# A change to a kernel

A Trainium2 kernel in raw Bass. Each change is traced through the code before it is run; then its result is given, and at the end why.

## The inputs

From the reference program:

~~~python
D_MODEL = 1024
BATCH = 1
SEQ = 256
DEPTH = 1
CHUNK = 64
D_MIX = 2 * D_MODEL
SSD_WIDTH = D_MIX // 2
SSD_HEAD_DIM = 64
SSD_HEADS = SSD_WIDTH // SSD_HEAD_DIM
SSD_GROUPS = 2
SSD_HPG = SSD_HEADS // SSD_GROUPS
SSD_STATE = 128
SSD_CONV = 4
SSD_CONV_CH = SSD_WIDTH + 2 * SSD_GROUPS * SSD_STATE
SC_WIDTH = D_MIX - SSD_WIDTH
SC_GROUP_DIM = 64
SC_GROUPS = SC_WIDTH // SC_GROUP_DIM
SC_CONV = 3
IN_COLS = SSD_WIDTH + SSD_CONV_CH + SSD_HEADS + 3 * SC_WIDTH
N_EXPERT_GROUPS = 4
EXPERTS_PER_GROUP = 8
N_EXPERTS = N_EXPERT_GROUPS * EXPERTS_PER_GROUP
TOP_K_IN_GROUP = 2
D_FF_EXPERT = D_MODEL // 2
EXPERT_BLOCK = 128
EPS = 1e-6
DEPTH_2 = 4
N_MIXERS = 3
N_FOX_LAYERS = (DEPTH_2 + 2) // 3
N_GLA_LAYERS = (DEPTH_2 + 1) // 3
N_GDN_LAYERS = DEPTH_2 // 3
RMS_EPS = 1e-6
FOX_HEADS = 8
FOX_HEAD_DIM = D_MODEL // FOX_HEADS
FOX_WIDTH = FOX_HEADS * FOX_HEAD_DIM
FOX_BLOCK = 128
FOX_FGATE_BIAS = 3.0
FOX_IN_DIM = 4 * FOX_WIDTH + FOX_HEADS
GLA_HEADS = 4
GLA_RANK = 16
def setup_inputs(seed=0):
    out = dict(first_inputs(seed))
    for name, value in second_inputs(seed + 1).items():
        if name != "x":
            out[name + "_2"] = value
    return out
def setup_inputs(seed=0):
    import zlib
    import numpy as np
    out = dict(_drawn_inputs(seed))
    spreads = {}
    factors = {'fox_q_gain_2': 8.0, 'fox_k_gain_2': 8.0, 'gla_o_gain_2': 4.555, 'gdn_o_gain_2': 5.685}
    for name, (base, spread) in spreads.items():
        noise = np.random.default_rng([zlib.crc32(name.encode()), seed]).standard_normal(out[name].shape)
        drawn = base * np.exp(spread * noise) if base else spread * noise
        out[name] = jnp.asarray(drawn.astype(out[name].dtype))
    for name, factor in factors.items():
        out[name] = (out[name] * factor).astype(out[name].dtype)
    return out
~~~

## The kernel

This version passes the check below. Parts that the changes do not touch are left out, as marked.

~~~python
from contextlib import ExitStack
import concourse.bass as bass
from concourse import mybir
F32 = mybir.dt.float32
F32R = mybir.dt.float32r
I32 = mybir.dt.int32
ALU = mybir.AluOpType
ACT = mybir.ActivationFunctionType
AX = mybir.AxisListType
P = 128
T = 256
NT = T // P
D = 1024
KD = D // P
BLK = 512
# ... lines 16 to 19 left out
UNITS = 4
UNIT = SLOT // UNITS
PARTS = 3
SSD_H, SSD_N = 16, 128
SSD_W, SSD_XBC = 1024, 1536
FOX_H = 8
# ... lines 26 to 29 left out
QUAD = 4
CAP = P // QUAD
# ... lines 32 to 41 left out
VCOL = {}
for _tab, _start in ((VEC_A, 0), (VEC_B, P)):
    for _name, _n in _tab:
        VCOL[_name] = _start
        _start += _n
LAYERS = ["ssd", "fox0", "gla", "gdn", "fox1"]
KINDS = {"ssd": ["channels"] * 11,
         "fox0": ["channels"] * 4 + ["tokens"] * 2 + ["channels"] * 2,
         "gla": ["channels"] * 2 + ["tokens"] * 2 + ["channels"] * 2,
# ... lines 51 to 60 stand in the diff
    UNIT_BASE[_l] = _n
    UNIT_BASE[_l + "_out"] = _n + UNITS * PROJ_BLOCKS[_l]
# ... lines 63 to 65 left out
RING_BASE, _n = {}, 0
for _l in LAYERS:
# ... lines 68 to 74 left out
ROWN = {}
_n = 0
for _name, _tiles in (("sc", 8), ("ssd", 8), ("fox0", 16), ("gla", 8), ("gdn_qk", 8), ("gdn_o", 8), ("fox1", 16)):
    ROWN[_name] = (len(ROWN), _n, _tiles)
# ... lines 79 to 91 stand in the diff
GDN_TANH_AFTER = (4, 6, 8, 10)
X_BEFORE = {"moe": 4, "fox0": 6, "gla": 10, "gdn": 14, "fox1": 18, "end": 22}
# ... lines 94 to 97 left out
SQ_BEFORE, _n = {}, 0
for _name in SQS:
    SQ_BEFORE[_name] = _n
    _n += 4 if _name in HALVED else 2
def build(nc, x_in, norm_mix, w_in, ssd_conv_w, ssd_conv_b, dt_bias, a_log, d_skip, ssd_norm, sc_conv_w,
# ... lines 103 to 106 left out
    with ctx:
# ... lines 108 to 115 left out
        hnT_h, hnT_l = sb("hnT_h", [P, KD, T], F32R), sb("hnT_l", [P, KD, T], F32R)
        w_h, w_l = sb("w_h", [P, PARTS, UNIT], F32R), sb("w_l", [P, PARTS, UNIT], F32R)
        cm = sb("cm", [P, 44, T])
        vtm = sb("vtm", [P, NT, D])
        sq = sb("sq", [P, 2, 4, T])
        onehot = sb("onehot", [P, 32])
        colsel64 = sb("colsel64", [P, 8, 16])
        ident = sb("ident", [P, P])
        ones = sb("ones", [P, P])
        qgain = sb("qgain", [P, 1])
# ... lines 126 to 129 left out
        negmask = sb("negmask", [P, 2, P])
        iota_i = sb("iota_i", [P, CAP], I32)
        iota = sb("iota", [P, CAP])
        vec = sb("vec", [P, 2 * P])
# ... lines 134 to 144 left out
        heads = sb("heads", [P, 3, 2 * 16])
        rows = sb("rows", [16, 4, T])
        fall = sb("fall", [P, T])
        tok = sb("tok", [P, 8, 16])
        count_i = sb("count_i", [1, 1], I32)
        bank = [ctx.enter_context(nc.psum_tensor(f"bank{i}", [P, 512], F32)) for i in range(8)]
        cmf = cm[:].rearrange("p a b -> p (a b)")
        hnTf = hnT[:].rearrange("p a b -> p (a b)")
        def tiles(a, n, inner=T):
            return cmf[:, a * T:(a + n) * T].rearrange("p (n i) -> p n i", i=inner)
        def b2(i):
            return bank[i][:].rearrange("p (a b) -> p a b", b=T)
        def b4(i):
            return bank[i][:].rearrange("p (a b) -> p a b", b=P)
        s = {n: sem(n) for n in (
# ... lines 160 to 168 left out
            "row_arg", "qk_ready", "row_ln", "row_ready", "row_turned", "col_ready",
            "ssd_conv_done", "ssd_xt_done", "ssd_xt_used", "ssd_g_done", "ssd_bc", "ssd_seg", "ssd_exp",
# ... lines 171 to 177 stand in the diff
            "gdn_xt", "gdn_xtc", "gdn_kt", "gdn_ktc", "gdn_bc", "gdn_arg", "gdn_exp", "gdn_x", "gdn_turned", "gdn_q_ready",
# ... lines 179 to 184 left out
        def column(r, R):
            return onehot[:, 15 - r:15 - r + R]
        def row_of(r, R, n=P):
            return ident[0:R, r:r + 1].to_broadcast([R, n])
# ... lines 189 to 208 left out
        N_EARLY, N_LATE = 8, 7 + NG
# ... lines 210 to 216 stand in the diff
        gla_states = (tiles(16, 4, GLA_DV), tiles(28, 4, GLA_DV))
        sqf = sq[:].rearrange("p a b c -> p (a b c)")
# ... lines 219 to 244 left out
        def part(x, u, width):
            return x[:, u % PARTS, :].rearrange("p (c n) -> p c n", n=width)
# ... lines 247 to 341 left out
            def link(ins):
                n[0] += 1
                ins.then_inc(s["pool_chain"], 1)
                pool.wait_ge(s["pool_chain"], n[0])
# ... lines 346 to 370 left out
        def _(act):
            n_link = [0]
            def link(ins):
                n_link[0] += 1
                ins.then_inc(s["act_chain"], 1)
                act.wait_ge(s["act_chain"], n_link[0])
# ... lines 377 to 399 left out
            def high(end):
                for u in range(n_high[0], end):
                    n, w, width = unit_of(u)
                    act.wait_ge(ready[n % SLOTS], slot_value(n))
                    if u >= PARTS:
                        act.wait_ge(s["unit_done"], u - PARTS + 1)
                    af(part(w_h, u, width), w, ACT.Copy).then_inc(s["high_ready"], 1)
                n_high[0] = max(n_high[0], end)
# ... lines 408 to 422 left out
            def out_high(name, pair, src, n=1):
                k = 2 * (pair % 4)
                if pair >= 4:
                    act.wait_ge(s["unit_done"], UNIT_BASE[name + "_out"] + UNITS + pair % 4 + 1)
                af(hnT_h[:, k:k + 2 * n, :], src, ACT.Copy).then_inc(s["out_high"], n)
            def norm_copies(u, col, split=True):
                for b in (0, 2):
                    act.wait_ge(s["turned"], 4 * u + b + 1)
                    for j in (0, 1):
                        i = af(hnT[:, 2 * b + j, :], b2(4 if b and not split else 6)[:, j, :], ACT.Copy,
                               scale=vec[:, col + 2 * b + j:col + 2 * b + j + 1])
# ... lines 434 to 437 left out
            def copy_bank(layer, b, dst, scale=1.0):
                g = PROJ_BASE[layer] + b
                done = bank_units(layer, b)
                high(min(done + PARTS, UNIT_BASE[layer + "_out"] + PARTS))
                act.wait_ge(s["unit_done"], done)
                af(dst, bank[g % 4][:], ACT.Copy, scale=scale).then_inc(s["proj_copied"], 1)
            def own_copies(layer, banks):
                act.wait_ge(s["proj_copied"], PROJ_BASE[layer] + banks)
            def squares(name, k, src):
                _, before, _ = ROWN[name]
                g = before // 4 + k
# ... lines 449 to 455 stand in the diff
                       ACT.Tanh).then_inc(s["z_tanh"], 1)
            def softplus_row(k, src, dst, parts):
                act.wait_ge(s["row_arg"], k)
                link(af(dst[0:parts], src[0:parts], ACT.Exp, scale=-1.0))
                af(dst[0:parts], dst[0:parts], ACT.Ln, bias=1.0).then_inc(s["row_ln"], 1)
# ... lines 461 to 493 left out
            for k in range(2):
# ... lines 495 to 501 stand in the diff
            af(tok[:, 4, :], tok[:, 4, :], ACT.Exp).then_inc(s["ssd_dte"], 1)
# ... lines 503 to 521 left out
                out_high("ssd", 4 + b, tiles(8 + 2 * b, 2))
# ... lines 523 to 554 left out
            def fox(occ, li, name):
# ... lines 556 to 559 left out
                for b in range(8):
                    copy_bank(name, b, cmf[:, 2 * b * T:(2 * b + 2) * T])
                    if b % 2:
                        own_copies(name, b + 1)
# ... lines 564 to 591 stand in the diff
                norm_copies(NORMS.index("gla"), VCOL["norm_w"] + 8)
                for b in range(4):
                    copy_bank("gla", b, cmf[:, 2 * b * T:(2 * b + 2) * T])
                    if b == 2:
                        act.wait_ge(s["gla_arg"], 1)
                        link(af(tf(20, 4), tf(20, 4), ACT.Exp, scale=-1.0))
                        af(tf(20, 4), tf(20, 4), ACT.Ln, bias=1.0).then_inc(s["gla_ln"], 1)
                for b in range(4):
                    copy_bank("gla", 4 + b, vtm[:, b % 2, (b // 2) * BLK:(b // 2 + 1) * BLK])
                    if b:
                        act.wait_ge(s["gla_dec"], 1)
                        dst, src, scale = ((20, 16, 1.0), (24, 16, -1.0), (28, 28, 1.0))[b - 1]
                        af(tf(dst, 4), tf(src, 4), ACT.Exp, scale=scale / 16).then_inc(s["gla_exp"], 1)
# ... lines 605 to 621 stand in the diff
                layer_start("gdn")
                norm_copies(NORMS.index("gdn"), VCOL["norm_w"] + 16)
                softplus_row(SOFT_USE["gdn"], rows[:, 1, :], rows[:, 2, :], 8)
                act.wait_ge(s["gdn_row_free"], 1)
                af(rows[0:8, 0], bank[5][0:8, T:2 * T], ACT.Exp, scale=-1.0).then_inc(s["gdn_beta_exp"], 1)
                for b in range(12):
                    copy_bank("gdn", b, tf(2 * b, 2), 0.5 if b >= 8 else 1.0)
                    if b in GDN_TANH_AFTER:
                        k = GDN_TANH_AFTER.index(b)
                        act.wait_ge(s["lin_ready"], 3 + k + 1)
                        af(vtm[:, 1, :], vtm[:, 0, :], ACT.Tanh).then_inc(s["tanh_ready"], 1)
                        if 1 <= k <= 2:
# ... lines 634 to 640 stand in the diff
                    for hf in (0, 1):
# ... lines 642 to 645 left out
                        af(g_d[hf], g_d[hf], ACT.Exp, scale=-1.0).then_inc(s["gdn_exp"], 1)
                    for hf in (0, 1):
                        act.wait_ge(s["gdn_turned"], 2 * c + hf + 1)
                        af(g_Q[hf], bank[g_banks[hf][3]][:], ACT.Copy).then_inc(s["gdn_q_ready"], 1)
                    for j in range(5):
                        for hf in (0, 1):
# ... lines 652 to 654 left out
                            af(g_Q[hf], bank[g_banks[hf][3]][:], ACT.Copy).then_inc(s["gdn_q_ready"], 1)
# ... lines 656 to 667 stand in the diff
            gla()
# ... lines 669 to 671 left out
        def _(dve):
            v = nc.vector
            n_link = [0]
            def link(ins):
                n_link[0] += 1
                ins.then_inc(s["dve_chain"], 1)
                dve.wait_ge(s["dve_chain"], n_link[0])
# ... lines 679 to 708 left out
            def low(end):
                for u in range(n_low[0], end):
                    _, w, width = unit_of(u)
                    dve.wait_ge(s["high_ready"], u + 1)
                    v.tensor_tensor(part(w_l, u, width), w, part(w_h, u, width).bitcast(F32),
                                    ALU.subtract).then_inc(s["low_ready"], 1)
                n_low[0] = max(n_low[0], end)
# ... lines 716 to 719 left out
            def out_low(name, pair, src, n=1):
                k = 2 * (pair % 4)
                dve.wait_ge(s["out_high"], PAIR_BASE[name] + pair + n)
                v.tensor_tensor(hnT_l[:, k:k + 2 * n, :], src, hnT_h[:, k:k + 2 * n, :].bitcast(F32),
                                ALU.subtract).then_inc(s["out_low"], n)
# ... lines 725 to 757 left out
            def row_roots(name, R, scale):
                r, before, n = ROWN[name]
                dve.wait_ge(s["sq_summed"], (before + n) // 4)
                n = NT * R
                link(v.tensor_scalar(heads[:, 0, 0:n], bank[SUM_BANK][:, 0:n], scale, EPS, ALU.mult, ALU.add))
                inverse_root(heads[:, 1, 0:n], heads[:, 0, 0:n], heads[:, 2, 0:n], (s["rownorm_ready"], r + 1))
# ... lines 764 to 770 stand in the diff
                    dve.wait_ge(s["spread_done"], g + 1)
                    for j in (0, 1):
                        i = 2 * b + j
                        x = use(i, b2(6 + g % 2)[:, (i // share) % 2, :])
                    x.then_inc(s["spread_used"], 1)
                    if split and b:
# ... lines 777 to 783 stand in the diff
                for k in range(4):
                    n, t = k // 2, k % 2
                    if k == 2 and following:
                        dve.wait_ge(s["ss_ready"], SQ_BEFORE[following] + 2)
                        link(v.tensor_scalar(ss[:, 10:12], ss[:, 8:10], 1.0 / D, EPS, ALU.mult, ALU.add))
                    low(min(done + UNITS * (n + 1) + PARTS, done + 2 * UNITS))
# ... lines 790 to 796 stand in the diff
                    v.scalar_tensor_tensor(out=z, in0=sq[:, b].rearrange("p a b -> p (a b)"), scalar=1.0, in1=z,
                                           op0=ALU.add, op1=ALU.mult).then_inc(s["z_ready"], 1)
                dve.wait_ge(s["z_ready"], 2 * li + 2)
# ... lines 800 to 889 left out
            v.tensor_tensor(tok[:, 4, :], bank[3][:, 2 * P:2 * P + 16], tok[:, 0, :], ALU.subtract).then_inc(s["ssd_dte_arg"], 1)
# ... lines 891 to 893 left out
            link(x)
# ... lines 895 to 901 stand in the diff
# ... lines 902 to 1050 left out
            dve.wait_ge(s["x_ready"], X_BEFORE["fox0"])
            def fox(occ, li, name):
                norm(name, VCOL["norm_w"] + 8 * (0 if occ == 0 else 3))
                low(UNIT_BASE[name] + PARTS)
                dve.wait_ge(s["small_done"], li + 1)
                softplus_args(SOFT_USE[name], FOX_H, bank[5][0:FOX_H, 0:T], cols[0:FOX_H, 2 + occ:3 + occ], -1.0)
# ... lines 1057 to 1108 stand in the diff
                return ones[0:R, 0:1].to_broadcast([R, n])
            def gla():
# ... lines 1111 to 1113 left out
                v.tensor_copy(rows[0:16, 0], bank[5][0:16, 0:T]).then_inc(s["gla_low"], 1)
# ... lines 1115 to 1137 left out
                dve.wait_ge(s["proj_copied"], PROJ_BASE["gla"] + 4)
                v.scalar_tensor_tensor(out=tf(0, 4), in0=tf(0, 4), scalar=float(GLA_DK) ** -0.5, in1=tf(20, 4),
                                       op0=ALU.mult, op1=ALU.mult)
# ... lines 1141 to 1147 stand in the diff
                    x = v.tensor_tensor(tiles(24 + 2 * k, 2, P), b4(k), upper64[:].unsqueeze(1).to_broadcast([P, 4, P]),
                                        ALU.mult)
                x.then_inc(s["gla_atc"], 1)
                for c in range(3):
                    state, before = gla_states[c % 2], gla_states[(c + 1) % 2]
# ... lines 1153 to 1175 left out
            def gdn():
# ... lines 1177 to 1188 left out
                v.reciprocal(rows[0:8, 0], rows[0:8, 0]).then_inc(s["row_ready"], 1)
                def gdn_conv(k):
                    copied("gdn", 2 * k + 2)
# ... lines 1192 to 1198 stand in the diff
                v.tensor_copy(tok[:, 5, 0:8], tok[:, 1, 0:8])
# ... lines 1200 to 1205 left out
                def qk_out(i, spread):
                    return v.scalar_tensor_tensor(out=cm[:, i, :], in0=spread, scalar=float(P) ** -0.5 if i < 4 else 1.0,
# ... lines 1208 to 1214 stand in the diff
                    v.tensor_tensor(vtm[:, c, hf * BLK:(hf + 1) * BLK].rearrange("p (h d) -> p h d", h=4), b4(k % 2),
# ... lines 1216 to 1297 left out
        def _(pe):
# ... lines 1299 to 1325 left out
            def products(dst, stationary, moving, start, stop):
                (sh, sl), (mh, ml) = stationary, moving
# ... lines 1328 to 1333 stand in the diff
                    for m in range(UNITS):
                        u, g = UNIT_BASE[name] + UNITS * i + m, PROJ_BASE[name] + 2 * i
                        if m == 0 and g >= 4:
                            pe.wait_ge(s["proj_copied"], g - 3)
                        if m == (2 if kind == "channels" else 0) and g >= 4:
                            pe.wait_ge(s["proj_copied"], g - 2)
                        pe.wait_ge(s["low_ready"], u + 1)
                        if kind == "channels":
                            wh, wl = part(w_h, u, P), part(w_l, u, P)
# ... lines 1343 to 1345 left out
                        else:
                            wh, wl = part(w_h, u, BLK), part(w_l, u, BLK)
# ... lines 1348 to 1353 left out
            def sum_squares(name, R, pick, batches=None):
                _, before, n = ROWN[name]
                for i in range(n):
                    if batches is not None and i // 4 not in batches:
                        continue
                    g = (before + i) // 4
                    if i % 4 == 0:
                        pe.wait_ge(s["sq_ready"], g + 1)
                    for t in range(NT):
                        x = mm(bank[SUM_BANK][:, t * R:(t + 1) * R], sq[:, g % 2, i % 4, t * P:(t + 1) * P], pick(i),
# ... lines 1364 to 1373 stand in the diff
                    for j in (0, 1):
                        picked = pick(2 * b + j)
                        m = P // len(picked)
                        for i, head in enumerate(picked):
                            for t in range(NT):
                                a = t * R + head
# ... lines 1380 to 1391 stand in the diff
                            pe.wait_ge(s["low_ready"], u + 1)
                            wh, wl = part(w_h, u, BLK), part(w_l, u, BLK)
                            for t in range(NT):
                                for j in (0, 1):
                                    k, tt = 2 * m + j, slice(t * P, (t + 1) * P)
                                    x = products(bank[t + 2 * n][:], (hnT_h[:, k, tt], hnT_l[:, k, tt]),
                                                 (wh[:, j, :], wl[:, j, :]), g == 0 and k == 0,
                                                 g == OUT_GROUPS[name] - 1 and k == KD - 1)
                            x.then_inc(s["unit_done"], 1)
# ... lines 1401 to 1554 left out
            with pe.If(passes > 1):
                with pe.Fori(1, passes) as p:
                    gather(p * (NQ + 1), p * NQ + 1)
                    def ov_slot(q, j):
                        pe.wait_ge(ov_ready, (p - 1) * (32 * NQ * MOE_STEPS) + q * (32 * MOE_STEPS) + 32 * (j + 1))
# ... lines 1560 to 1567 stand in the diff
            def fox(occ, li, name):
                norm(name)
                normed(name)
# ... lines 1571 to 1615 stand in the diff
                small(bank[5][0:16, 0:T], w_low)
# ... lines 1617 to 1663 left out
            def gdn():
                norm("gdn")
                normed("gdn")
                small(bank[5][0:8, 0:T], w_ab[:, :, 0:8], last=False)
# ... lines 1668 to 1674 stand in the diff
                project("gdn", 3, 4)
# ... lines 1676 to 1681 left out
                pe.wait_ge(s["proj_copied"], PROJ_BASE["gdn"] + 12)
# ... lines 1683 to 1707 left out
                for c in range(NT):
# ... lines 1709 to 1718 left out
                    for j in range(6):
                        for hf in (0, 1):
                            Q, QT = blocks(g_Q[hf]), blocks(g_QT[hf])
# ... lines 1722 to 1729 left out
                        for hf in (0, 1):
                            QT, R = blocks(g_QT[hf]), blocks(g_R[hf])
# ... lines 1732 to 1779 left out
def kernel(**inputs):
# ... lines 1781 to 1785 left out
    for name in _INS:
# ... lines 1787 to 1790 left out
        args.append(nc.dram_tensor(f"in_{name}", a.shape, F32, kind="ExternalInput").ap())
# ... lines 1792 to 1795 left out
~~~

## The check

Each version is built for the chip and then run in the instruction-level simulator with its race detector on. The run must end, and the outputs must be finite and agree with the reference within bounds. A version can fail by a data race, a semaphore race, a deadlock, NaN or inf, wrong values, a read of memory that it has not written, or a refusal by the build. The simulator fills memory that was never written with NaN and refuses most reads of bytes that still belong to an earlier tile. The race detector takes semaphore waits and drains, with what follows from them, as order. Queue order serves between TensorE's matmuls and transposes, except in the row-tile case below; on another engine it does not order a compute instruction's write after an earlier compute instruction's read, whatever the distance. It also counts as data races, when nothing orders them, two engines on one PSUM bank and 32-partition quadrant, reads included; two matmuls from different row tiles of one tiling mode into one bank and quadrant; and two Pool instructions in which different Q7 cores both read or both write the same 16 partitions, the cores being counted from each operand's start partition. A wait on an engine's compute instruction covers its earlier compute instructions. Most reads of SBUF or PSUM bytes last written under another tensor's name are refused, padding included.

## Change 1, to the kernel above

~~~diff
--- before.py
+++ after.py
@@ -51,10 +51,12 @@
          "gdn": ["channels"] * 6}
 KINDS["fox1"] = KINDS["fox0"]
 PROJ_BLOCKS = {_l: len(KINDS[_l]) for _l in LAYERS}
+FOX_Z = 6
+COPIED_BLOCKS = {_l: FOX_Z if _l in ("fox0", "fox1") else PROJ_BLOCKS[_l] for _l in LAYERS}
 PROJ_BASE, _n = {}, 0
 for _l in LAYERS:
     PROJ_BASE[_l] = _n
-    _n += 2 * PROJ_BLOCKS[_l]
+    _n += 2 * COPIED_BLOCKS[_l]
 OUT_GROUPS = {_l: 2 if _l == "ssd" else 1 for _l in LAYERS}
 UNIT_BASE, PAIR_BASE, _n, _m = {}, {}, 0, 0
 for _l in LAYERS:
@@ -79,13 +81,16 @@
     _n += _tiles
 SOFT_USE = {"ssd": 1, "fox0": 2, "gdn": 3, "fox1": 4}
 ROW_USE = {"ssd": 1, "fox0": 2, "gdn": 3, "fox1": 4}
+ROW_TURN = {"ssd": 1, "gdn": 2}
+Z_USE = {"ssd": 0, "gla": 1, "gdn": 2}
 SHARE = {"ssd": 4, "gla": 2}
-SPREAD_BASE, SPREAD_END, _n = {}, [], 0
+SPREAD_PAIRS = {_name: 4 if _name in ("fox0", "fox1") else ROWN[_name][2] // 2 for _name in ROWN}
+SPREAD_BASE, SPREAD_USED, SPREAD_END, _n, _m = {}, {}, [], 0, 0
 for _name in ROWN:
-    SPREAD_BASE[_name] = _n
-    _, _before, _tiles = ROWN[_name]
-    for _i in range(_tiles // 2 // SHARE.get(_name, 1)):
-        SPREAD_END.append(_before // 2 + (_i + 1) * SHARE.get(_name, 1))
+    SPREAD_BASE[_name], SPREAD_USED[_name] = _n, _m
+    for _i in range(SPREAD_PAIRS[_name] // SHARE.get(_name, 1)):
+        _m += SHARE.get(_name, 1)
+        SPREAD_END.append(_m)
         _n += 1
 SUM_BANK = 4
 SSD_TANH_AFTER = (4, 7, 10)
@@ -171,7 +176,8 @@
             "ssd_m", "ssd_y", "ssd_dte_arg", "ssd_dte", "ssd_xdte", "ssd_state", "ssd_state_used", "ssd_yready",
             "rt_done", "rt_arg", "rt_exp", "rt_mask", "rt_rank", "rt_passes", "moe_sel", "moe_sg", "moe_gath", "moe_xg", "moe_tanh",
             "moe_h", "moe_gt", "moe_gtc", "moe_ht", "moe_htc", "moe_ya", "moe_yd", "moe_scat", "moe_acc", "moe_done",
-            "fox_s", "fox_l", "fox_e", "fox_p", "fox_t", "fox_tc", "fox_o", "fox_oc",
+            "fox_fall", "fox_bias", "fox_s", "fox_l", "fox_e", "fox_p", "fox_t", "fox_tc", "fox_o", "fox_oc",
+            "fox_zt", "fox_z",
             "gla_low", "gla_gate", "gla_arg", "gla_ln", "gla_dec", "gla_exp", "gla_qk", "gla_at", "gla_atc", "gla_kt",
             "gla_ktc", "gla_st", "gla_stc", "gla_o", "gla_oc",
             "gdn_row_free", "gdn_beta_exp", "gdn_last", "gdn_col_arg", "gdn_col_exp", "gdn_conv_done", "gdn_qk_ready",
@@ -210,7 +216,9 @@
         f_l = [cmf[:, 24 * T + i * 384:24 * T + (i + 1) * 384] for i in (0, 1)]
         f_p = [cmf[:, 27 * T + i * 384:27 * T + (i + 1) * 384] for i in (0, 1)]
         f_pt = [cmf[:, 30 * T + i * 384:30 * T + (i + 1) * 384] for i in (0, 1)]
-        f_banks = (0, 1, 4)
+        f_near = tiles(34, 4, P)
+        f_far = hnTf.rearrange("p (h s) -> p h s", h=FOX_H)
+        f_tanh = sq[:].rearrange("p a b c -> p (a b) c")
         f_n = tiles(33, 1, 2)[:, 0:2, :]
         f_s = tiles(33, 1, 2)[:, 2:4, :]
         f_r = tiles(33, 1, 2)[:, 4:6, :]
@@ -449,7 +457,7 @@
                 if g >= 2:
                     act.wait_ge(s["sq_summed"], g - 1)
                 af(sq[:, g % 2].rearrange("p a b -> p (a b)"), src, ACT.Square).then_inc(s["sq_ready"], 1)
-            def silu_z(li, z0, summed):
+            def silu_z(z0, summed):
                 act.wait_ge(s["sq_summed"], summed)
                 for b in (0, 1):
                     af(sq[:, b].rearrange("p a b -> p (a b)"), cmf[:, (z0 + 4 * b) * T:(z0 + 4 * b + 4) * T],
@@ -495,7 +503,7 @@
                 act.wait_ge(s["ssd_conv_done"], 3 + k + 1)
                 squares("sc", k, cmf[:, (36 + 4 * k) * T:(40 + 4 * k) * T])
             own_copies("ssd", 22)
-            silu_z(0, 0, 2)
+            silu_z(0, 2)
             act.wait_ge(s["spread_used"], 4)
             out_high("ssd", 0, tiles(36, 8), 4)
             act.wait_ge(s["ssd_dte_arg"], 1)
@@ -564,28 +572,42 @@
                         squares(name, b // 2, cmf[:, (2 * b - 2) * T:(2 * b + 2) * T])
                 for b in range(4):
                     copy_bank(name, 8 + b, vtm[:, b % 2, (b // 2) * BLK:(b // 2 + 1) * BLK])
-                for b in range(4):
-                    copy_bank(name, 12 + b, cmf[:, (16 + 2 * b) * T:(18 + 2 * b) * T], 0.5)
-                own_copies(name, 16)
-                silu_z(li, 16, ROWN[name][1] // 4 + 4)
+                own_copies(name, 12)
+                z0 = UNIT_BASE[name] + UNITS * FOX_Z
                 def exponentials(h):
                     act.wait_ge(s["fox_l"], occ * FOX_H + h + 1)
                     for t, (a, b) in enumerate(((0, P), (P, 3 * P))):
                         i = af(f_p[h % 2][:, a:b], f_l[h % 2][:, a:b], ACT.Exp, bias=f_n[:, h % 2, t:t + 1],
                                accum_out=f_s[:, h % 2, t:t + 1])
                     i.then_inc(s["fox_e"], 1)
+                def turned_copy(h):
+                    act.wait_ge(s["fox_t"], occ * FOX_H + h + 1)
+                    af(f_pt[h % 2], bank[4 + h % 2][:, 0:3 * P], ACT.Copy).then_inc(s["fox_tc"], 1)
+                def gate_tanh(h):
+                    act.wait_ge(s["unit_done"], z0 + h + 1)
+                    af(f_tanh[:, h, :], b2(2 + h // 2 % 2)[:, h % 2, :], ACT.Tanh, scale=0.5).then_inc(s["fox_zt"], 1)
+                def pair_high(p):
+                    act.wait_ge(s["fox_oc"], occ * FOX_H + 2 * p + 2)
+                    if p == 0:
+                        act.wait_ge(s["unit_done"], z0 + FOX_H)
+                    out_high(name, p, tiles(16 + 2 * p, 2))
+                act.wait_ge(s["sq_summed"], ROWN[name][1] // 4 + 4)
+                high(z0 + 3)
+                gate_tanh(0)
+                high(z0 + 4)
                 exponentials(0)
                 for h in range(FOX_H):
-                    k = occ * FOX_H + h
+                    if h >= 1:
+                        turned_copy(h - 1)
+                    high(z0 + h + 5)
                     if h < FOX_H - 1:
+                        gate_tanh(h + 1)
                         exponentials(h + 1)
-                    act.wait_ge(s["fox_t"], k + 1)
-                    af(f_pt[h % 2], bank[2 + h % 2][:, 0:3 * P], ACT.Copy).then_inc(s["fox_tc"], 1)
-                    if h >= 2 and h % 2 == 0:
-                        act.wait_ge(s["fox_oc"], k)
-                        out_high(name, h // 2 - 1, tiles(14 + h, 2))
-                act.wait_ge(s["fox_oc"], (occ + 1) * FOX_H)
-                out_high(name, 3, tiles(22, 2))
+                    if h >= 6:
+                        pair_high(h - 6)
+                turned_copy(7)
+                pair_high(2)
+                pair_high(3)
                 high(UNIT_BASE[name + "_out"] + 2 * UNITS)
             def gla():
                 layer_start("gla")
@@ -605,17 +627,17 @@
                 for b in range(4):
                     copy_bank("gla", 8 + b, cmf[:, (8 + 2 * b) * T:(10 + 2 * b) * T], 0.5)
                 own_copies("gla", 12)
-                silu_z(2, 8, ROWN["fox0"][1] // 4 + 4)
+                silu_z(8, ROWN["fox0"][1] // 4 + 4)
                 act.wait_ge(s["gla_kt"], 1)
                 for k in (0, 1):
                     i = af(tf(40 + 2 * k, 2), bank[2 + k][:], ACT.Copy)
                 i.then_inc(s["gla_ktc"], 1)
-                act.wait_ge(s["z_ready"], 6)
+                act.wait_ge(s["z_ready"], 2 * Z_USE["gla"] + 2)
                 for k in range(2):
                     act.wait_ge(s["gla_oc"], 2 * k + 2)
                     squares("gla", k, tf(32 + 4 * k, 4))
                 for b in range(4):
-                    act.wait_ge(s["spread_used"], ROWN["gla"][1] // 2 + b + 1)
+                    act.wait_ge(s["spread_used"], SPREAD_USED["gla"] + b + 1)
                     out_high("gla", b, tiles(8 + 2 * b, 2))
                 high(UNIT_BASE["gla_out"] + 2 * UNITS)
             def gdn():
@@ -634,7 +656,7 @@
                             act.wait_ge(s["gdn_conv_done"], k)
                             squares("gdn_qk", k - 1, tf(4 * (k - 1), 4))
                 own_copies("gdn", 12)
-                silu_z(3, 16, ROWN["gdn_qk"][1] // 4 + 2)
+                silu_z(16, ROWN["gdn_qk"][1] // 4 + 2)
                 act.wait_ge(s["gdn_col_arg"], 1)
                 af(tok[:, 4:6, 0:8], tok[:, 4:6, 0:8], ACT.Exp).then_inc(s["gdn_col_exp"], 1)
                 for c in range(NT):
@@ -656,12 +678,12 @@
                     for hf in (0, 1):
                         act.wait_ge(s["gdn_uw"], 2 * c + hf + 1)
                         af(g_u[2 * c + hf], bank[g_banks[hf][3]][:], ACT.Copy).then_inc(s["gdn_u_ready"], 1)
-                act.wait_ge(s["z_ready"], 8)
+                act.wait_ge(s["z_ready"], 2 * Z_USE["gdn"] + 2)
                 for k in range(2):
                     act.wait_ge(s["gdn_oc"], 2 * k + 2)
                     squares("gdn_o", k, tf(4 * k, 4))
                 for b in range(4):
-                    act.wait_ge(s["spread_used"], ROWN["gdn_o"][1] // 2 + b + 1)
+                    act.wait_ge(s["spread_used"], SPREAD_USED["gdn_o"] + b + 1)
                     out_high("gdn", b, tiles(16 + 2 * b, 2))
                 high(UNIT_BASE["gdn_out"] + 2 * UNITS)
             fox(0, 1, "fox0")
@@ -764,7 +786,7 @@
             def rownorm(name, R, scale, use, split=None, roots=True):
                 if roots:
                     row_roots(name, R, scale)
-                _, before, n = ROWN[name]
+                n = 2 * SPREAD_PAIRS[name]
                 share = SHARE.get(name, 1)
                 for b in range(n // 2):
                     g = SPREAD_BASE[name] + b // share
@@ -777,7 +799,7 @@
                         out_low(split[0], split[1] + b - 1, tiles(split[2] + 2 * b - 2, 2))
                 if split:
                     out_low(split[0], split[1] + n // 2 - 1, tiles(split[2] + n - 2, 2))
-                dve.wait_ge(s["spread_used"], (before + n) // 2)
+                dve.wait_ge(s["spread_used"], SPREAD_USED[name] + SPREAD_PAIRS[name])
             def add_projection(li):
                 done = UNIT_BASE[LAYERS[li] + "_out"] + 2 * UNITS * (OUT_GROUPS[LAYERS[li]] - 1)
                 following = ["moe", "gla", "gdn", "fox1", None][li]
@@ -790,7 +812,8 @@
                     dve.wait_ge(s["unit_done"], done + UNITS * (n + 1))
                     dst = x_res[:, t, n * BLK:(n + 1) * BLK]
                     v.tensor_tensor(dst, bank[t + 2 * n][:], dst, ALU.add).then_inc(s["x_ready"], 1)
-            def silu_z(li, z0):
+            def silu_z(name, z0):
+                li = Z_USE[name]
                 for b in (0, 1):
                     dve.wait_ge(s["z_tanh"], 2 * li + b + 1)
                     z = tf(z0 + 4 * b, 4)
@@ -895,7 +918,7 @@
             dve.wait_ge(s["ssd_dte"], 1)
             v.tensor_tensor(hn[:, 0, :].rearrange("p (h d) -> p h d", d=64), xdt[:, 0, :].rearrange("p (h d) -> p h d", d=64),
                             tok[:, 4, :].unsqueeze(2).to_broadcast([P, 16, 64]), ALU.mult).then_inc(s["ssd_xdte"], 1)
-            silu_z(0, 0)
+            silu_z("ssd", 0)
             out_low("ssd", 0, tiles(36, 8), 4)
             dve.wait_ge(s["ssd_state"], 1)
             for g in range(2):
@@ -1057,52 +1080,74 @@
                 softplus_tail(FOX_H, rows[0:FOX_H, 1])
                 link(v.tensor_tensor_scan(rows[0:FOX_H, 3], ones[0:FOX_H, 0:1].to_broadcast([FOX_H, T]), rows[0:FOX_H, 1], 0.0, ALU.mult, ALU.subtract))
                 v.tensor_scalar(fall[0:FOX_H, :], rows[0:FOX_H, 3], -1.0, None, ALU.mult).then_inc(s["row_ready"], 1)
-                low(UNIT_BASE[name] + 2 * UNITS + PARTS)
-                dve.wait_ge(s["row_turned"], ROW_USE[name])
-                link(v.tensor_copy(tok[:, 5:7, 0:FOX_H], bank[5][:, T:T + 16].rearrange("p (a b) -> p a b", a=2)))
-                def qk_out(i, spread):
-                    gain = VCOL["fox_q_gain"] + occ if i < 8 else VCOL["fox_k_gain"] + occ
-                    if i < 8:
-                        return v.scalar_tensor_tensor(out=cm[:, i, :], in0=spread, scalar=qgain[:, 0:1], in1=cm[:, i, :],
-                                                      op0=ALU.mult, op1=ALU.mult)
-                    return v.scalar_tensor_tensor(out=cm[:, i, :], in0=spread, scalar=vec[:, gain:gain + 1], in1=cm[:, i, :],
+                low(UNIT_BASE[name] + 3 * UNITS + PARTS)
+                for p in range(4):
+                    k = 4 * occ + p
+                    dve.wait_ge(s["fox_bias"], k + 1)
+                    fallen = b2(6 + p % 2)
+                    v.tensor_tensor(f_near.rearrange("p a b -> p (a b)").rearrange("p (h s) -> p h s", s=P)[:, 2 * p:2 * p + 2, :],
+                                    fallen[:, :, 0:P], negmask[:, 1, :].unsqueeze(1).to_broadcast([P, 2, P]), ALU.add)
+                    v.tensor_tensor(f_far[:, 2 * p:2 * p + 2, :], fallen,
+                                    negmask[:].rearrange("p a b -> p (a b)").unsqueeze(1).to_broadcast([P, 2, T]),
+                                    ALU.add).then_inc(s["fox_fall"], 1)
+                    low(UNIT_BASE[name] + 4 * UNITS + p + 1)
+                dve.wait_ge(s["fox_fall"], 4 * occ + 4)
+                qcol, kcol = VCOL["fox_q_gain"] + occ, VCOL["fox_k_gain"] + occ
+                link(v.tensor_scalar(qgain[:, 0:1], vec[:, qcol:qcol + 1], float(P) ** -0.5, vec[:, kcol:kcol + 1],
+                                     ALU.mult, ALU.mult))
+                low(UNIT_BASE[name] + 5 * UNITS)
+                row_roots(name, 16, 1.0 / P)
+                def key_out(i, spread):
+                    return v.scalar_tensor_tensor(out=cm[:, 8 + i, :], in0=spread, scalar=qgain[:, 0:1], in1=cm[:, 8 + i, :],
                                                   op0=ALU.mult, op1=ALU.mult)
-                qcol = VCOL["fox_q_gain"] + occ
-                link(v.tensor_scalar(qgain[:, 0:1], vec[:, qcol:qcol + 1], float(P) ** -0.5, None, ALU.mult))
-                low(UNIT_BASE[name] + 7 * UNITS + PARTS)
-                rownorm(name, 16, 1.0 / P, qk_out)
+                z0 = UNIT_BASE[name] + UNITS * FOX_Z
+                low(z0 + 2)
+                rownorm(name, 16, 1.0 / P, key_out, roots=False)
                 dve.sem_inc(s["qk_ready"], 1)
-                low(UNIT_BASE[name + "_out"] + PARTS)
-                silu_z(li, 16)
+                low(z0 + 3)
                 def logits(h):
                     dve.wait_ge(s["fox_s"], occ * FOX_H + h + 1)
-                    src = bank[f_banks[h % 3]]
-                    v.scalar_tensor_tensor(out=f_l[h % 2][:, 0:P], in0=src[:, 0:P], scalar=tok[:, 5, h:h + 1],
-                                           in1=negmask[:, 1, :], op0=ALU.add, op1=ALU.add)
+                    src = bank[h % 2]
+                    v.scalar_tensor_tensor(out=f_l[h % 2][:, 0:P], in0=src[:, 0:P], scalar=heads[:, 1, h:h + 1],
+                                           in1=f_near.rearrange("p a b -> p (a b)")[:, h * P:(h + 1) * P],
+                                           op0=ALU.mult, op1=ALU.add)
                     link(v.scalar_tensor_tensor(out=f_l[h % 2][:, P:3 * P], in0=src[:, P:3 * P],
-                                                scalar=tok[:, 6, h:h + 1], in1=negmask[:].rearrange("p a b -> p (a b)"),
-                                                op0=ALU.add, op1=ALU.add))
+                                                scalar=heads[:, 1, 16 + h:17 + h], in1=f_far[:, h, :],
+                                                op0=ALU.mult, op1=ALU.add))
                     v.tensor_reduce(f_n[:, h % 2, 0:1], f_l[h % 2][:, 0:P], AX.X, ALU.max, negate=True)
                     v.tensor_reduce(f_n[:, h % 2, 1:2], f_l[h % 2][:, P:3 * P], AX.X, ALU.max,
                                     negate=True).then_inc(s["fox_l"], 1)
+                def probabilities(h):
+                    dve.wait_ge(s["fox_e"], occ * FOX_H + h + 1)
+                    link(v.reciprocal(f_r[:, h % 2, :], f_s[:, h % 2, :]))
+                    v.tensor_scalar(f_p[h % 2][:, 0:P], f_p[h % 2][:, 0:P], f_r[:, h % 2, 0:1], None, ALU.mult)
+                    v.tensor_scalar(f_p[h % 2][:, P:3 * P], f_p[h % 2][:, P:3 * P], f_r[:, h % 2, 1:2], None,
+                                    ALU.mult).then_inc(s["fox_p"], 1)
+                def gate(h):
+                    dve.wait_ge(s["fox_zt"], occ * FOX_H + h + 1)
+                    v.scalar_tensor_tensor(out=cm[:, 16 + h, :], in0=f_tanh[:, h, :], scalar=1.0,
+                                           in1=b2(2 + h // 2 % 2)[:, h % 2, :], op0=ALU.add,
+                                           op1=ALU.mult).then_inc(s["fox_z"], 1)
+                def gated(h):
+                    dve.wait_ge(s["fox_o"], occ * FOX_H + h + 1)
+                    dve.wait_ge(s["fox_z"], occ * FOX_H + h + 1)
+                    v.scalar_tensor_tensor(out=cm[:, 16 + h, :], in0=b2(6 + h // 2 % 2)[:, h % 2, :], scalar=0.5,
+                                           in1=cm[:, 16 + h, :], op0=ALU.mult, op1=ALU.mult).then_inc(s["fox_oc"], 1)
                 logits(0)
-                logits(1)
-                for h in range(FOX_H + 1):
-                    k = occ * FOX_H + h
-                    if h < FOX_H:
-                        dve.wait_ge(s["fox_e"], k + 1)
-                        link(v.reciprocal(f_r[:, h % 2, :], f_s[:, h % 2, :]))
-                        v.tensor_scalar(f_p[h % 2][:, 0:P], f_p[h % 2][:, 0:P], f_r[:, h % 2, 0:1], None, ALU.mult)
-                        v.tensor_scalar(f_p[h % 2][:, P:3 * P], f_p[h % 2][:, P:3 * P], f_r[:, h % 2, 1:2], None,
-                                        ALU.mult).then_inc(s["fox_p"], 1)
-                    if h >= 1:
-                        dve.wait_ge(s["fox_o"], k)
-                        z = cm[:, 16 + h - 1, :]
-                        v.tensor_tensor(z, bank[6 + (h - 1) % 2][:, 0:T], z, ALU.mult).then_inc(s["fox_oc"], 1)
-                    if h < FOX_H - 2:
-                        logits(h + 2)
-                    if h >= 3 and h % 2:
-                        out_low(name, (h - 3) // 2, tiles(13 + h, 2))
+                low(z0 + 4)
+                for h in range(FOX_H):
+                    probabilities(h)
+                    if h < FOX_H - 1:
+                        logits(h + 1)
+                    low(z0 + h + 5)
+                    gate(h)
+                    if h >= 2:
+                        gated(h - 2)
+                    if h >= 6:
+                        out_low(name, h - 6, tiles(4 + 2 * h, 2))
+                gated(6)
+                out_low(name, 2, tiles(20, 2))
+                gated(7)
                 out_low(name, 3, tiles(22, 2))
                 add_projection(li)
             def ones_free(R, n):
@@ -1141,7 +1186,7 @@
                 link(v.tensor_tensor(tf(28, 4), tf(4, 4), tf(28, 4), ALU.mult))
                 v.tensor_tensor(tf(4, 4), tf(4, 4), tf(24, 4), ALU.mult).then_inc(s["gla_qk"], 1)
                 low(UNIT_BASE["gla_out"] + PARTS)
-                silu_z(2, 8)
+                silu_z("gla", 8)
                 dve.wait_ge(s["gla_qk"], 1)
                 dve.wait_ge(s["gla_at"], 1)
                 for k in (0, 1):
@@ -1192,7 +1237,7 @@
                     turned = bank_units("gdn", GDN_TANH_AFTER[k]) + PARTS
                     conv_silu(3 + k, 4 * k, VCOL["gdn_conv_w"] + 4 * k, 16, None, (s["gdn_conv_done"], k + 1), turned, turned)
                 gdn_conv(0)
-                dve.wait_ge(s["row_turned"], ROW_USE["gdn"])
+                dve.wait_ge(s["row_turned"], ROW_TURN["gdn"])
                 v.tensor_copy(tok[:, 0:4, 0:8], bank[5][:, T:T + 32].rearrange("p (a b) -> p a b", a=4)).then_inc(s["col_ready"], 1)
                 dve.wait_ge(s["col_ready"], 2)
                 v.tensor_scalar(tok[:, 6:8, 0:8], tok[:, 2:4, 0:8], -1.0, None, ALU.mult)
@@ -1208,7 +1253,7 @@
                                                   in1=cm[:, i, :], op0=ALU.mult, op1=ALU.mult)
                 rownorm("gdn_qk", 8, 1.0, qk_out)
                 dve.sem_inc(s["gdn_qk_ready"], 1)
-                silu_z(3, 16)
+                silu_z("gdn", 16)
                 for k in range(4):
                     c, hf = k // 2, k % 2
                     dve.wait_ge(s["gdn_xt"], k + 1)
@@ -1328,6 +1373,16 @@
                 mm(dst, sh, mh, start=start, stop=False)
                 mm(dst, sh, ml, start=False, stop=False)
                 return mm(dst, sl, mh, start=False, stop=stop)
+            def gate_unit(name, occ, h):
+                u = UNIT_BASE[name] + UNITS * FOX_Z + h
+                if h >= 4:
+                    pe.wait_ge(s["fox_z"], occ * FOX_H + 2 * (h // 2 - 2) + 2)
+                pe.wait_ge(s["low_ready"], u + 1)
+                wh, wl = part(w_h, u, P), part(w_l, u, P)
+                for k in range(KD):
+                    x = products(b2(2 + h // 2 % 2)[:, h % 2, :], (wh[:, k, :], wl[:, k, :]),
+                                 (hnT_h[:, k, :], hnT_l[:, k, :]), k == 0, k == KD - 1)
+                x.then_inc(s["unit_done"], 1)
             def project(name, first, end):
                 for i in range(first, end):
                     kind = KINDS[name][i]
@@ -1364,10 +1419,10 @@
                                start=(i == 0 and t == 0), stop=(i == n - 1 and t == NT - 1), skip_group_check=True)
                     if i % 4 == 3:
                         x.then_inc(s["sq_summed"], 1)
-            def spread(name, R, pick):
-                r, _, n = ROWN[name]
+            def spread(name, R, pick, batches=None):
+                r, _, _ = ROWN[name]
                 pe.wait_ge(s["rownorm_ready"], r + 1)
-                for b in range(n // 2 // SHARE.get(name, 1)):
+                for b in range(SPREAD_PAIRS[name] // SHARE.get(name, 1)) if batches is None else batches:
                     g = SPREAD_BASE[name] + b
                     if g >= 2:
                         pe.wait_ge(s["spread_used"], SPREAD_END[g - 2])
@@ -1380,12 +1435,14 @@
                                 x = mm(b2(6 + g % 2)[m * i:m * i + m, j, t * P:(t + 1) * P],
                                        heads[:, 1, a:a + 1].to_broadcast([P, m]), ident[:], start=True, stop=True)
                     x.then_inc(s["spread_done"], 1)
-            def out_projection(name, groups=None):
+            def out_projection(name, groups=None, steps=range(2 * UNITS)):
                 for g in (range(OUT_GROUPS[name]) if groups is None else groups):
                     for n in (0, 1):
                         if name == "ssd" and g == 0 and n == 1:
                             pe.wait_ge(s["ssd_yready"], 1)
                         for m in range(UNITS):
+                            if UNITS * n + m not in steps:
+                                continue
                             u = UNIT_BASE[name + "_out"] + UNITS * (2 * g + n) + m
                             if n == 0:
                                 pe.wait_ge(s["out_low"], PAIR_BASE[name] + 4 * g + m + 1)
@@ -1560,8 +1617,8 @@
                         return ring[:, 0, :]
                     with pe.Fori(0, NQ) as q:
                         pe_quad(q, p * NQ + q, p * (NQ + 1) + q, ov_slot, ov_used)
-            def turn_rows(use, name, pairs):
-                pe.wait_ge(s["row_ready"], use)
+            def turn_rows(name, pairs):
+                pe.wait_ge(s["row_ready"], ROW_USE[name])
                 for k, (src, R) in enumerate(pairs):
                     x = tr(bank[5][:, T + R * k:T + R * k + R], src, ident[0:R, 0:R])
                 x.then_inc(s["row_turned"], 1)
@@ -1571,45 +1628,75 @@
                 small(bank[5][0:FOX_H, 0:T], w_f[:, occ])
                 split_ready(name)
                 project(name, 0, 2)
-                turn_rows(ROW_USE[name], name, [(rows[0:FOX_H, 3, t * P:(t + 1) * P], FOX_H) for t in range(NT)])
-                for k in range(4):
-                    project(name, 2 + k, 3 + k)
-                    sum_squares(name, 16, lambda i: column(i, 16), [k])
-                project(name, 6, 7)
-                spread(name, 16, lambda i: [i])
-                project(name, 7, 8)
-                pe.wait_ge(s["proj_copied"], PROJ_BASE[name] + 16)
-                pe.wait_ge(s["qk_ready"], occ + 1)
+                def bias(p):
+                    pe.wait_ge(s["row_ready"], ROW_USE[name])
+                    if p >= 2:
+                        pe.wait_ge(s["fox_fall"], 4 * occ + p - 1)
+                    for j in (0, 1):
+                        x = mm(b2(6 + p % 2)[:, j, :], row_of(2 * p + j, P), fall[:], start=True, stop=True)
+                    x.then_inc(s["fox_bias"], 1)
+                project(name, 2, 3)
+                sum_squares(name, 16, lambda i: column(i, 16), [0])
+                project(name, 3, 4)
+                sum_squares(name, 16, lambda i: column(i, 16), [1])
+                bias(0)
+                bias(1)
+                project(name, 4, 5)
+                sum_squares(name, 16, lambda i: column(i, 16), [2, 3])
+                bias(2)
+                bias(3)
+                project(name, 5, 6)
+                def keys(batches):
+                    spread(name, 16, lambda i: [8 + i], batches)
                 def scores(h):
                     k = occ * FOX_H + h
-                    if h >= 3:
-                        pe.wait_ge(s["fox_l"], k - 2)
+                    if h >= 2:
+                        pe.wait_ge(s["fox_l"], k - 1)
                     q, kk = cm[:, h, :], cm[:, 8 + h, :]
                     for t, (a, b) in enumerate(((0, P), (P, 3 * P))):
-                        mm(bank[f_banks[h % 3]][:, a:b], q[:, t * P:(t + 1) * P], kk[:, 0:b - a], start=True, stop=False)
-                        x = mm(bank[f_banks[h % 3]][:, a:b], row_of(h, P), fall[:, 0:b - a], start=False, stop=True)
+                        x = mm(bank[h % 2][:, a:b], q[:, t * P:(t + 1) * P], kk[:, 0:b - a], start=True, stop=True)
                     x.then_inc(s["fox_s"], 1)
-                for h in range(3):
-                    scores(h)
-                for h in range(FOX_H):
+                def turn(h):
                     k = occ * FOX_H + h
                     pe.wait_ge(s["fox_p"], k + 1)
                     if h >= 2:
                         pe.wait_ge(s["fox_tc"], k - 1)
                     for j in range(3):
-                        x = tr(bank[2 + h % 2][:, j * P:(j + 1) * P], f_p[h % 2][:, j * P:(j + 1) * P], ident[:])
+                        x = tr(bank[4 + h % 2][:, j * P:(j + 1) * P], f_p[h % 2][:, j * P:(j + 1) * P], ident[:])
                     x.then_inc(s["fox_t"], 1)
-                    if h < FOX_H - 3:
-                        scores(h + 3)
+                def values(h):
+                    k = occ * FOX_H + h
                     pe.wait_ge(s["fox_tc"], k + 1)
-                    if h >= 2:
-                        pe.wait_ge(s["fox_oc"], k - 1)
-                    o, pt = bank[6 + h % 2], f_pt[h % 2]
+                    if h >= 4:
+                        pe.wait_ge(s["fox_oc"], occ * FOX_H + 2 * (h // 2 - 2) + 2)
+                    o, pt = b2(6 + h // 2 % 2)[:, h % 2, :], f_pt[h % 2]
                     mm(o[:, 0:P], vtm[:, 0, h * P:(h + 1) * P], pt[:, 0:P], start=True, stop=True)
                     mm(o[:, P:T], vtm[:, 0, h * P:(h + 1) * P], pt[:, P:2 * P], start=True, stop=False)
                     mm(o[:, P:T], vtm[:, 1, h * P:(h + 1) * P], pt[:, 2 * P:3 * P], start=False, stop=True)\
                         .then_inc(s["fox_o"], 1)
-                out_projection(name)
+                pe.wait_ge(s["proj_copied"], PROJ_BASE[name] + 12)
+                gate_unit(name, occ, 0)
+                pe.wait_ge(s["fox_fall"], 4 * occ + 4)
+                keys([0, 1])
+                gate_unit(name, occ, 1)
+                keys([2, 3])
+                pe.wait_ge(s["qk_ready"], occ + 1)
+                scores(0)
+                scores(1)
+                for h in range(6):
+                    gate_unit(name, occ, h + 2)
+                    if h >= 1:
+                        values(h - 1)
+                    turn(h)
+                    scores(h + 2)
+                values(5)
+                turn(6)
+                out_projection(name, steps=[0])
+                values(6)
+                turn(7)
+                out_projection(name, steps=[1])
+                values(7)
+                out_projection(name, steps=range(2, 2 * UNITS))
             def gla():
                 norm("gla")
                 normed("gla")
@@ -1668,7 +1755,7 @@
                 small(bank[5][0:8, T:2 * T], w_ab[:, :, 8:16])
                 split_ready("gdn")
                 project("gdn", 0, 2)
-                turn_rows(ROW_USE["gdn"], "gdn", [(r[0:8, t * P:(t + 1) * P], 8) for r in (fall, rows[:, 0]) for t in range(NT)])
+                turn_rows("gdn", [(r[0:8, t * P:(t + 1) * P], 8) for r in (fall, rows[:, 0]) for t in range(NT)])
                 project("gdn", 2, 3)
                 pe.wait_ge(s["col_ready"], 2)
                 mm(bank[5][:, T + 32:T + 40], row_of(P - 1, P), tok[:, 0, 0:8], start=True, stop=True).then_inc(s["gdn_last"], 1)
~~~

### Trace

**Step 1. Hunks in order.**
- `FOX_Z = 6` and `COPIED_BLOCKS`: fox layers count 12 copied banks, not 16, in `PROJ_BASE`.
- `ROW_TURN`, `Z_USE`, `SPREAD_PAIRS`, `SPREAD_USED`, `SPREAD_END`: new bases for `row_turned`, `z_tanh`/`z_ready`, `spread_used`. Fox spreads 4 pairs.
- Semaphores `fox_fall`, `fox_bias`, `fox_zt`, `fox_z` are added.
- `f_near` is tiles 34..37, `f_far` is all of `hnT`, `f_tanh` is `sq`; `f_banks` goes.
- ACT `silu_z` loses `li`. ACT fox: `gate_tanh` reads banks 2/3, `turned_copy` reads banks 4/5, `pair_high` feeds `hnT_h`.
- gla and gdn: waits re-indexed.
- DVE `rownorm`, `silu_z` and fox: the `fallen` adds (banks 6/7), `key_out`, `logits` (banks 0/1), `gate` (banks 2/3), `gated` (banks 6/7).
- PE: `gate_unit` (banks 2/3), `spread` with batches, `out_projection` with steps, `turn_rows`, and fox with `bias`, `keys`, `scores`, `turn`, `values`.

**Step 2. Bank numbering.** `PROJ_BASE` is ssd 0, fox0 22, gla 34 (was 38), gdn 46, fox1 58. 34 and 38 are both 2 mod 4, and 58 is 2 mod 4 as well. Fox now drops 4 banks, so `g % 4` is preserved. `UNIT_BASE` still adds 4 units for each of 8 blocks, so z0 = base + 24 and z0 + 8 is the out base. Consistent.

**Step 3. Spread counts.** Pairs are sc 4, ssd 4, fox0 4, gla 4, gdn_qk 4, gdn_o 4, fox1 4. `SPREAD_USED["gla"]` is 12 and `gdn_o` is 20. `rownorm` makes 4 increments for fox, with `n = 8`, so its final wait of `SPREAD_USED + 4` is met. For `z_ready`, gla waits 4 and gdn waits 6, which match uses 1 and 2. `row_turned` is now raised by ssd and gdn only, so a wait of 2 fits.

**Step 4. Does the algebra hold?** The score is q·k, times `heads[:, 1, h]` (the query root per token), with `qgain` = q_gain·k_gain/sqrt(128) in the keys. Near and far masks carry the decay by key. The dropped per-query term is constant along a row, and softmax removes it. The gate is (tanh(z/2)+1)·z, and 0.5 is applied in `gated`. Values look right. Key roots use `pick` 8+i, matching `cm[:, 8 + i]`.

**Step 5. Could the interleaving deadlock?** PE `gate_unit(4)` waits for `fox_z` 2 at its h=2 trip. DVE gives that at h=1, after `logits(2)`, which needs `scores(2)` from PE trip 0. ACT's `high(z0+6)` needs `unit_done` z0+3, which is `gate_unit(2)`, also PE trip 0. At the end, `out_projection(steps=[0])` needs `out_low` 1. DVE issues it at h=6 after `gated(4)`, and `values(4)` ran in PE trip 5. DVE h=7 needs `low(z0+12)`, so unit z0+11 must be high, which needs `unit_done` z0+9, which is step 0. The order advances and no cycle appears.

**Step 6. Reuse of `hnT_h` and banks 0/1.** `pair_high(0)` waits for `unit_done` z0+8, so every gate unit has read `hnT_h`. `out_projection` step 0 writes banks 0 and 1. Its `out_low` wait follows `logits(7)` on DVE, and that instruction is covered. Closed by `pe.wait_ge(s["out_low"], ...)`.

**Step 7. Are PE and ACT kept apart in bank 2?** Gate units 0 and 1 share it: `b2(2 + h // 2 % 2)[:, h % 2, :]` gives bank 2 halves 0 and 1, on all four quadrants. ACT issues `high(z0 + 3)`, then `gate_tanh(0)`, which waits only for `unit_done` z0+1 and reads bank 2 half 0. PE then issues `keys([0, 1])` and `gate_unit(1)`, which writes bank 2 half 1. Its waits:
- `h >= 4` is false, so there is no `fox_z` wait.
- `low_ready` z0+2 comes from `low(z0 + 2)`, which needs `high_ready` z0+2. `high(z0 + 3)` raises that before `gate_tanh(0)`.
- `keys` needs `rownorm_ready`, from `row_roots`, and older `spread_used` values; neither depends on `fox_zt`.
- `fox_fall` comes from DVE adds made before that.

So `unit_done` orders unit 0 before the tanh, but nothing orders the tanh against unit 1. The Trainium skill's PSUM page says that different columns of one bank and quadrant still collide between engines, and that they must be guarded by bank × quadrant. This is an unordered write against a read.

**Step 8. ACT against DVE in bank 2.** DVE `gate(0)` reads `b2(2)[:, 0, :]` after `fox_zt` 1. Before it stands `low(z0 + 5)`, which waits for `high_ready` z0+5. ACT raises that just before `gate_tanh(1)`, which reads `b2(2)[:, 1, :]`. `gate(0)` does not wait for `fox_zt` 2, and `gate_tanh(1)` waits only for `unit_done` z0+2. Two reads by different engines in one bank are unordered, and the checker counts reads.

**Step 9. Banks 6 and 7.** `values(0)` and `values(1)` both use bank 6. `values(1)`, in PE trip 2, waits for `fox_tc` 2 and for nothing from `fox_oc`, since `if h >= 4` is false. DVE `gated(0)`, in trip 2, waits for `fox_o` 1 and reads half 0. Its preceding `probabilities(2)` and `logits(3)` need `scores(3)` at most, which PE issues before `values(1)`. So the pair is unordered as well. The pair wait protects only reuse four heads later.

**Step 10. Other new bank uses.** `bias` fills both halves of a bank before raising `fox_bias`, and the next use of that bank waits for `fox_fall`. `turn` uses whole banks 4/5 per head under `fox_tc`, and `scores` uses whole banks 0/1 under `fox_l`. The sums in bank 4 are read by `row_roots` before `turn(0)`, through `rownorm_ready`. These are clean.

**Step 11. `f_tanh` on `sq`.** Every square is summed before use: ACT waits for `sq_summed` base + 4 ahead of `gate_tanh(0)`. For the next layer's first square in `sq`, the later ordering runs through `fox_oc` and `out_high`. No fault is seen in the printed lines.

**Step 12. Weighing.** Index changes, values and progress all hold. Packing two heads into one bank leaves neighbouring halves to different engines without a wait. The earliest case is `gate_unit(1)` against `gate_tanh(0)`; `gate_tanh(1)` against `gate(0)` and `values(1)` against `gated(0)` follow. The missing order does not depend on timing, so the race detector should report a PSUM bank conflict in fox0.

Verdict before the run: it fails with a data race (chance of passing: 6 in 100).

### Result

The version deadlocked.

~~~text
DeadlockException: Deadlock detected!
simulate(): machine quiescent with 54 timeline(s) still parked — deadlock:
  core 0 I-10447: parked on SemWait { wait: SyncWait { sync_type: semaphore, id: 96, ant_name: Some("barrier_Pool_Activation_PE_DVE_SP_gather"), wait_mode: sem_ge_imm, wait_value: Some(4), wait_reg: None }, receive_overhead_ns: 8 }
  core 0 I-1098: parked on SemWait { wait: SyncWait { sync_type: semaphore, id: 130, ant_name: Some("unit_done"), wait_mode: sem_ge_imm, wait_value: Some(76), wait_reg: None }, receive_overhead_ns: 8 }
  core 0 I-2815: parked on SemWait { wait: SyncWait { sync_type: semaphore, id: 187, ant_name: Some("fox_bias"), wait_mode: sem_ge_imm, wait_value: Some(1), wait_reg: None }, receive_overhead_ns: 7 }
[cut]
~~~

## Trying a fix

The cut message shows waits for `unit_done` 76 and `fox_bias` 1. With a fox0 base of likely 60, `low(UNIT_BASE[name] + 3 * UNITS + PARTS)` reaches 75, then DVE waits for `fox_bias`. PE raises it only after `project(name, 3, 4)`, whose last unit needs `low_ready` 76; ACT needs that unit's `unit_done` 76. The change's `low` line closed this cycle. The loop repeats it: after p = 1 `low` stands at 78, while `bias(2)` follows `project(name, 4, 5)`, which needs 80. With PE's order kept, a repair must split 76 units before the first wait and 80 before the third; raising these bounds does that. The pairings of steps 7 to 9 remain, so here each head gets its own bank until its reader has finished.

~~~diff
--- before.py
+++ after.py
@@ -586,5 +586,5 @@
                 def gate_tanh(h):
                     act.wait_ge(s["unit_done"], z0 + h + 1)
-                    af(f_tanh[:, h, :], b2(2 + h // 2 % 2)[:, h % 2, :], ACT.Tanh, scale=0.5).then_inc(s["fox_zt"], 1)
+                    af(f_tanh[:, h, :], b2(2 + h % 2)[:, 0, :], ACT.Tanh, scale=0.5).then_inc(s["fox_zt"], 1)
                 def pair_high(p):
                     act.wait_ge(s["fox_oc"], occ * FOX_H + 2 * p + 2)
@@ -1081,5 +1081,5 @@
                 link(v.tensor_tensor_scan(rows[0:FOX_H, 3], ones[0:FOX_H, 0:1].to_broadcast([FOX_H, T]), rows[0:FOX_H, 1], 0.0, ALU.mult, ALU.subtract))
                 v.tensor_scalar(fall[0:FOX_H, :], rows[0:FOX_H, 3], -1.0, None, ALU.mult).then_inc(s["row_ready"], 1)
-                low(UNIT_BASE[name] + 3 * UNITS + PARTS)
+                low(UNIT_BASE[name] + 4 * UNITS)
                 for p in range(4):
                     k = 4 * occ + p
@@ -1091,5 +1091,5 @@
                                     negmask[:].rearrange("p a b -> p (a b)").unsqueeze(1).to_broadcast([P, 2, T]),
                                     ALU.add).then_inc(s["fox_fall"], 1)
-                    low(UNIT_BASE[name] + 4 * UNITS + p + 1)
+                    low(UNIT_BASE[name] + 4 * UNITS + 2 * p + 2)
                 dve.wait_ge(s["fox_fall"], 4 * occ + 4)
                 qcol, kcol = VCOL["fox_q_gain"] + occ, VCOL["fox_k_gain"] + occ
@@ -1127,10 +1127,10 @@
                     dve.wait_ge(s["fox_zt"], occ * FOX_H + h + 1)
                     v.scalar_tensor_tensor(out=cm[:, 16 + h, :], in0=f_tanh[:, h, :], scalar=1.0,
-                                           in1=b2(2 + h // 2 % 2)[:, h % 2, :], op0=ALU.add,
+                                           in1=b2(2 + h % 2)[:, 0, :], op0=ALU.add,
                                            op1=ALU.mult).then_inc(s["fox_z"], 1)
                 def gated(h):
                     dve.wait_ge(s["fox_o"], occ * FOX_H + h + 1)
                     dve.wait_ge(s["fox_z"], occ * FOX_H + h + 1)
-                    v.scalar_tensor_tensor(out=cm[:, 16 + h, :], in0=b2(6 + h // 2 % 2)[:, h % 2, :], scalar=0.5,
+                    v.scalar_tensor_tensor(out=cm[:, 16 + h, :], in0=b2(6 + h % 2)[:, 0, :], scalar=0.5,
                                            in1=cm[:, 16 + h, :], op0=ALU.mult, op1=ALU.mult).then_inc(s["fox_oc"], 1)
                 logits(0)
@@ -1376,10 +1376,10 @@
             def gate_unit(name, occ, h):
                 u = UNIT_BASE[name] + UNITS * FOX_Z + h
-                if h >= 4:
-                    pe.wait_ge(s["fox_z"], occ * FOX_H + 2 * (h // 2 - 2) + 2)
+                if h >= 2:
+                    pe.wait_ge(s["fox_z"], occ * FOX_H + h - 1)
                 pe.wait_ge(s["low_ready"], u + 1)
                 wh, wl = part(w_h, u, P), part(w_l, u, P)
                 for k in range(KD):
-                    x = products(b2(2 + h // 2 % 2)[:, h % 2, :], (wh[:, k, :], wl[:, k, :]),
+                    x = products(b2(2 + h % 2)[:, 0, :], (wh[:, k, :], wl[:, k, :]),
                                  (hnT_h[:, k, :], hnT_l[:, k, :]), k == 0, k == KD - 1)
                 x.then_inc(s["unit_done"], 1)
@@ -1668,7 +1668,7 @@
                     k = occ * FOX_H + h
                     pe.wait_ge(s["fox_tc"], k + 1)
-                    if h >= 4:
-                        pe.wait_ge(s["fox_oc"], occ * FOX_H + 2 * (h // 2 - 2) + 2)
-                    o, pt = b2(6 + h // 2 % 2)[:, h % 2, :], f_pt[h % 2]
+                    if h >= 2:
+                        pe.wait_ge(s["fox_oc"], k - 1)
+                    o, pt = b2(6 + h % 2)[:, 0, :], f_pt[h % 2]
                     mm(o[:, 0:P], vtm[:, 0, h * P:(h + 1) * P], pt[:, 0:P], start=True, stop=True)
                     mm(o[:, P:T], vtm[:, 0, h * P:(h + 1) * P], pt[:, P:2 * P], start=True, stop=False)
~~~

The `low` bounds become 76, then 78, 80, 82 and 84, so both projections before their `bias` calls can finish. Each gate and value head owns a bank until `fox_z` or `fox_oc` frees it two heads later. The tighter waits could form a new cycle, but `gate_unit(h + 2)` needs only `gate(h)`, whose inputs come from earlier trips, and `values(h)` needs only `gated(h - 2)`. A race in left-out lines, or over reused tiles, remains the main risk. Chance of passing: 77 in 100.

The patched version passed the check.

The pass confirms that the raised `low` bounds with the per-head banks remove the deadlock in the simulator; nothing was run on a chip. No run tested the bank hunks alone. The faults are cured, and halves of banks 2, 3, 6 and 7 are given up. Issuing `bias(0)` before `project(name, 3, 4)` would also cure the first wait. "needs only `gate(h)`" and "needs only `gated(h - 2)`" are false: `low_ready` and `fox_tc` are awaited too.

## Why change 1 failed

The code and the message decide the case: a wait must not precede, on its own engine, the increments that its producer needs first. Before the change, DVE's wait here was for `row_turned`. PE raised that after `project(name, 0, 2)`, 8 units, and `low(UNIT_BASE[name] + 2 * UNITS + PARTS)` had prepared 11. A chip would hang too; the Trainium skill's hang page lists unsatisfiable semaphore waits as a cause.

The trace in hindsight. Step 5 went wrong. It asked "Could the interleaving deadlock?" but began at `gate_unit(4)`, assuming that PE and DVE get through projection and bias. No step compared DVE's `low(UNIT_BASE[name] + 3 * UNITS + PARTS)` with the 16 units ahead of `bias(0)`. Its "no cycle appears" is false, and step 10 called the `bias` handshake clean without asking whether `fox_bias` could be raised. Step 12's "progress all hold" falls with them, and so does the verdict that a data race would be reported.

The conflicts in steps 7 to 9 stand on the printed waits but come later, and no run reached them. The check counts such conflicts as data races. The patched version gives each head its own bank and waits for that bank's reader, so it does not contain them.

To carry over. When a change puts a new handshake between projection blocks, count the units that PE needs before it can signal, and compare that with how far DVE's `low(...)` has gone before it waits. Do this from the first block and for every trip of the handshake, before tracing the later loop.
